# A change to a kernel

A Trainium2 kernel in raw Bass. Each change is traced through the code before it is run; then its result is given, and at the end why.

## The inputs

From the reference program:

~~~python
D_MODEL = 1024
BATCH = 1
SEQ = 256
DEPTH = 1
CONV_A_WIDTH = 512
CONV_A_K = 3
DN_HEADS = 8
DN_DK = 128
DN_DV = 128
DN_CONV_K = 5
CHUNK = 64
DN_QK = DN_HEADS * DN_DK
DN_VW = DN_HEADS * DN_DV
N_BRANCH = 2
D_FF = 2816
N_MOD = 9
EPS = 1e-6
SPLIT_SIZES = (
    CONV_A_WIDTH,
    CONV_A_WIDTH,
    CONV_A_WIDTH,
    2 * DN_QK + DN_VW,
    DN_VW,
    4 * DN_HEADS,
    N_BRANCH * D_MODEL,
)
IN_COLS = sum(SPLIT_SIZES)
SPLIT_OFFSETS = tuple(int(v) for v in np.cumsum(SPLIT_SIZES)[:-1])
DEPTH_2 = 2
N_MIXERS = 2
N_ATTN_LAYERS = (DEPTH_2 + 1) // 2
N_MLSTM_LAYERS = DEPTH_2 // 2
DA_HEADS = 8
DA_HEAD_DIM = 64
DA_V_DIM = 2 * DA_HEAD_DIM
DA_PROJ = 3 * DA_HEADS * 2 * DA_HEAD_DIM
Q_BLOCK = 128
REL_BUCKETS = 32
REL_MAX_DIST = 128
ML_HEADS = 4
ML_V_DIM = D_MODEL // ML_HEADS
ML_QK_DIM = ML_V_DIM // 2
ML_CHUNK = 64
CONV_WIDTH = 4
ML_QK_WIDTH = 2 * ML_HEADS * ML_QK_DIM
ML_V_WIDTH = ML_HEADS * ML_V_DIM
D_FF_2 = 4 * D_MODEL
_drawn_inputs = setup_inputs
def setup_inputs(seed=0):
    out = dict(first_inputs(seed))
    for name, value in second_inputs(seed + 1).items():
        if name != "x":
            out[name + "_2"] = value
    return out
def setup_inputs(seed=0):
    import zlib
    import numpy as np
    out = dict(_drawn_inputs(seed))
    spreads = {}
    factors = {'norm_ffn1': 4.169,
     'dn_norm': 8.0,
     'norm_ffn2': 7.014,
     'attn_lambda_q1_2': 8.0,
     'mlstm_norm_2': 2.844,
     'mlstm_b_i_2': 64.0,
     'mlstm_conv_b_2': 33.446,
     'mlstm_head_norm_2': 3.848}
    for name, (base, spread) in spreads.items():
        noise = np.random.default_rng([zlib.crc32(name.encode()), seed]).standard_normal(out[name].shape)
        drawn = base * np.exp(spread * noise) if base else spread * noise
        out[name] = __import__('jax').numpy.asarray(drawn.astype(out[name].dtype))
    for name, factor in factors.items():
        out[name] = (out[name] * factor).astype(out[name].dtype)
    return out
~~~

## The kernel

This version passes the check below. Parts that the changes do not touch are left out, as marked.

~~~python
from contextlib import ExitStack
import concourse.bass as bass
import numpy as np
from concourse import mybir
F32 = mybir.dt.float32
F32R = mybir.dt.float32r
ALU = mybir.AluOpType
ACT = mybir.ActivationFunctionType
AX = mybir.AxisListType
P = 128
S = 256
D = 1024
KD = D // P
# ... lines 14 to 19 left out
CH = 64
# ... lines 21 to 26 left out
ML_H = 4
SLAB = 256
SLOTS = 4
HALVES = 4
# ... lines 31 to 37 left out
def constants():
    r = np.arange(P)
    half, loc = r // CH, r % CH
# ... lines 41 to 78 left out
    after = np.where(k[None, :] >= q[:, None], 0.0, NEG)
# ... lines 80 to 88 left out
class Chain:
    def __init__(self, engine, sem):
        self.engine, self.sem, self.n = engine, sem, 0
    def link(self, instruction):
        instruction.then_inc(self.sem, 1)
        self.n += 1
        self.engine.wait_ge(self.sem, self.n)
class Follow:
    def __init__(self, engine, sem):
        self.engine, self.sem, self.n = engine, sem, {}
    def next(self, name, steps=1):
        self.n[name] = self.n.get(name, 0) + steps
        self.engine.wait_ge(self.sem(name), self.n[name])
class Plan:
    def __init__(self):
        self.slab, self.slabs, self.loads, self.sums, self.key = {}, [], [], {}, []
        self.uses, self.due = [0, 0, 0, 0], []
        self.shared, self.seen = {}, {0: 0, 1: 0, 10: 0}
    def weight(self, key, w, k0, nk, col, wide=False):
        self.slab[key] = len(self.slabs)
# ... lines 109 to 114 left out
        if key[0] in ("ada", "mod") and key[1] in APART:
            b = 5 if key[0] == "ada" else 6
            at = b - 4
        elif key in (("m0d", 0), ("m1d", 0)):
# ... lines 119 to 121 left out
        elif key[0] in PAIRED:
# ... lines 123 to 144 left out
    def bank(self, *key):
        return self.sums[key]
def make_plan(A):
    plan = Plan()
# ... lines 149 to 155 left out
    plan.ada(1, False, halves=(0,))
    plan.due = [("ada", 3)]
# ... lines 158 to 193 left out
    for kind, key in FIRST + FILL:
# ... lines 195 to 228 left out
    for kind, j in MSLABS:
# ... lines 230 to 238 left out
MSLABS = ([("mqk", 0), ("mqk", 2), ("mvo", 0), ("mqk", 1), ("mvo", 1), ("mqk", 3)]
          + [("mvo", j) for j in range(2, 8)])
# ... lines 241 to 247 left out
def with_ada(items, pairs):
    out = []
    for i, item in enumerate(items):
# ... lines 251 to 266 left out
def build(nc, A, out):
# ... lines 268 to 271 left out
    plan = make_plan(A)
# ... lines 273 to 276 left out
    with ctx:
# ... lines 278 to 280 left out
        w_hi = [at(f"w_hi{i}", [P, 4, SLAB], F32R, (32 + 4 * i) * KB) for i in range(HALVES)]
        w_lo = [at(f"w_lo{i}", [P, 4, SLAB], F32R, (48 + 4 * i) * KB) for i in range(HALVES)]
        hT = at("hT", [P, KD, S], F32, 64 * KB)
        u_hl = at("u_hl", [P, KD, 2, S], F32R, 72 * KB)
        u_hi, u_lo = u_hl[:, :, 0, :], u_hl[:, :, 1, :]
# ... lines 286 to 290 left out
        def sm(name, shape, dt=F32):
            nonlocal o
            x = at(name, shape, dt, o)
            o += (4 * int(np.prod(shape[1:])) + 31) // 32 * 32
            return x
        prm = sm("prm", [P, 3 * P])
        modc = sm("modc", [P, NMOD * KD])
        cact = sm("cact", [P, KD])
        cpad = sm("cpad", [P, KD, 32])
        gcol = sm("gcol", [P, 4 * KD])
        wg2g = sm("wg2g", [P, KD, 2 * ML_H])
        cc = sm("cc", [P, 4])
# ... lines 303 to 308 stand in the diff
        lamv = sm("lamv", [P, 4, 64])
        lam = sm("lam", [P, 8])
        stat = sm("stat", [P, 48])
        bif = sm("bif", [4, 2])
        wg2 = sm("wg2", [P, KD, 2 * ML_H])
        wba = sm("wba", [P, KD, 4 * HD])
        act_mark = sm("act_mark", [P, 1])
        big = (o + 31) // 32 * 32
        def cs(name):
            a, n = C_at[name]
            return cst[:, a:a + n]
# ... lines 320 to 327 left out
        sq2 = [at(f"sq2_{i}", [P, 2, S], F32, big + x * KB) for i, x in enumerate((70, 72, 74, 64))]
# ... lines 329 to 372 left out
        aT = [at(f"aT{i}", [P, 384], F32, big + x * KB) for i, x in enumerate((55, 80, 82, 84, 70, 71.5, 73, 74.5))]
# ... lines 374 to 382 left out
        vo = at("vo", [P, 16, S], F32, big + 8 * KB)
        vt3 = at("vt3", [P, 2, 8, P], F32, big + 24 * KB)
# ... lines 385 to 387 left out
        acol = at("acol", [P, 2, 2 * ML_H], F32, big + 50 * KB)
        ss2 = at("ss2", [P, 2 * ML_H], F32, big + 51 * KB)
        den2 = at("den2", [P, 2 * ML_H], F32, big + 51 * KB + 64)
        dsq2 = at("dsq2", [P, 2 * ML_H], F32, big + 51 * KB + 128)
# ... lines 392 to 402 left out
        def bank(i):
            return ps[i][:, :]
        def two_heads(b, part):
            return bank(b)[:, part * S:(part + 1) * S].rearrange("q (h c) -> q h c", h=2)
        def two(b):
            return bank(b).rearrange("p (k t) -> p k t", k=2)
        SEM = {}
        def s(name):
            if name not in SEM:
                SEM[name] = ctx.enter_context(nc.semaphore(name))
            return SEM[name]
        raw_loaded = [s(f"raw_loaded{r}") for r in range(SLOTS)]
        bank_free = {b: s(f"bank_free{b}") for b in (0, 1, 3, 5, 6, 10, 13)}
        halves_done = s("halves_done")
# ... lines 417 to 439 left out
        def kparts(nk):
            return (range(0, min(4, nk)), range(4, nk))
# ... lines 442 to 445 left out
        def raw_half(n, h):
# ... lines 447 to 450 left out
            ks = kparts(nk)[h]
# ... lines 452 to 456 left out
        def low_ready(n, h):
            if h:
                return s("lo_ready1"), sum(raw_half(m, 1)[1] for m in range(n + 1))
            if by_pool(n):
                return s("lo_ready_pool"), by_gpsimd.index(n) + 1
            return s("lo_ready0"), by_vector.index(n) + 1
# ... lines 463 to 474 left out
        LATE = NORMS[3:]
        MID = {"f1": 0, "f2": 11, "m0": 22, "m1": 38}
        @block.sync
        def _(sp):
            def load(i):
                kind, n = plan.loads[i]
                r = i % SLOTS
                if i >= SLOTS:
# ... lines 483 to 489 left out
                    else:
                        for h in range(2):
                            sem, count = low_ready(m, h)
                            sp.wait_ge(sem, count)
# ... lines 494 to 505 left out
            for i in range(len(plan.loads)):
# ... lines 507 to 514 left out
                if 17 <= i < 21:
                    j, n = i - 17, ("a_log_fwd", "a_log_bwd", "dt_bias_fwd", "dt_bias_bwd")[i - 17]
                    sp.dma_start(abc[:, j, :], A[n].broadcast_to([P, HD])).then_inc(s("abc_in"), 16)
                if 21 <= i < 25:
                    j, n = i - 21, ("q1", "q2", "k1", "k2")[i - 21]
                    sp.dma_start(lamv[:, j, :], A[f"attn_lambda_{n}_2"].broadcast_to([P, 64])).then_inc(s("small_in"), 16)
# ... lines 521 to 536 left out
        def _(pool):
            pool.memset(cpad, 0.0).then_inc(s("cpad_zero"), 1)
            for n in range(LAST + 1):
                for h in ((0, 1) if by_pool(n) else (1,)):
                    src, k = raw_half(n, h)
                    half = (2 * n + h) % HALVES
                    pool.wait_ge(hi_ready, 2 * n + h + 1)
                    for kt in range(k):
                        pool.tensor_tensor(w_lo[half][:, kt, :], src[:, kt, :], w_hi[half][:, kt, :].bitcast(F32),
                                           ALU.subtract).then_inc(low_ready(n, h)[0], 1)
                if plan.key[n][0] == "aqkv" and 4 <= AQKV.index(plan.key[n][1]) < 8:
# ... lines 548 to 553 left out
                    for k in (2 * c, 2 * c + 1):
                        pool.wait_ge(s("first_gain"), k + 1)
                        pool.tensor_tensor(hT[:, k, :], hT[:, k, :], rstd, ALU.mult).then_inc(s("first_h"), 1)
        @block.tensor
        def _(pe):
            def open_bank(*key):
                b, before = plan.bank(*key)
                if before:
                    pe.wait_ge(bank_free[b], before)
                for other, n in plan.shared.get(key, ()):
                    pe.wait_ge(bank_free[other], n)
                return b
            def ada_sums(p, halves=(0, 1)):
                b = open_bank("ada", p) if 0 in halves else plan.bank("ada", p)[0]
                for a in halves:
                    r = arrived(pe, ("ada", 2 * p + a))
                    for k in range(4):
                        mm = pe.matmul(bank(b)[32 * k:32 * k + 32, :], cpad[:, 4 * a + k, :], raw4[r][:, k, :],
                                       start=(a == 0), stop=(a == 1), skip_group_check=True)
                    mm.then_inc(s("ada_sums"), 1)
            def mod_sums(p):
                if p in BY_VECTOR:
                    pe.wait_ge(s("row_sums"), 2 * BY_VECTOR.index(p) + 2)
                else:
                    b, before = plan.bank("ada", p)
                    pe.wait_ge(bank_free[b], before + 1)
                b = open_bank("mod", p)
                for q in range(4):
                    x = row_at(p)[:, q * P:(q + 1) * P]
                    if p in BY_VECTOR:
                        mm = pe.matmul(bank(b)[:, q:q + 1], x, cs("ones")[:, 0:1], start=True, stop=True, skip_group_check=True)
# ... lines 585 to 590 stand in the diff
                sem, count = low_ready(n, h)
                ks = range(0, 4) if wide else kparts(nk)[h]
                if h == 0:
                    pe.wait_ge(sem, count)
                by_tile = ready and ready[2] == 1
                for m, kt in [(m, kt) for kt in ks for m in range(2)] if by_tile else [(m, kt) for m in range(2) for kt in ks]:
                    if m == 0 and kt in between:
                        between[kt]()
                    if m == 0 and h:
                        pe.wait_ge(sem, count - (ks.stop - 1 - kt))
                    if m == 0 and ready and kt % ready[2] == 0:
                        pe.wait_ge(ready[0], ready[1] + (k0 + kt) // ready[2] + 1)
                    x, y = (w[i][:, kt - ks.start, m * P:(m + 1) * P] for w in (w_hi, w_lo))
                    z = hl(k0 + kt)
                    if b >= 10:
                        o = bank(b - 10 + m)
                        pe.matmul(two(b - 10 + m), x, z, start=(first and kt == ks.start), stop=False,
                                  skip_group_check=True)
                        mm = pe.matmul(o[:, 0:S], y, z[:, 0, :], start=False, stop=(last and kt == ks.stop - 1),
                                       skip_group_check=True)
                        continue
                    for q, (a, c) in enumerate(((x, 0), (x, 1), (y, 0))):
                        mm = pe.matmul(bank(b)[:, m * S:(m + 1) * S], a, z[c] if type(z) is tuple else z[:, c, :],
                                       start=(first and m == 0 and kt == ks.start and q == 0),
                                       stop=(last and kt == ks.stop - 1 and q == 2), skip_group_check=True)
                mm.then_inc(halves_done, 1)
            U, MIDS = (lambda k: u_hl[:, k]), (lambda k: mid_hl[:, :, k])
            MH = lambda k: (m_hl[0][:, k, :], m_hl[1][:, k, :])
            def slab(key, group, hl, q=0, nq=1, ready=None):
                n = plan.slab[key]
                b = open_bank(*group) if q == 0 else plan.bank(*group)[0]
                half(n, 0, b, hl, q == 0, False, ready)
                half(n, 1, b, hl, False, q == nq - 1, ready)
            def u_ready(norm):
                return s("u_ready"), 8 * SPLIT.index(norm), 1
            def first_slab(ready):
# ... lines 627 to 629 left out
                half(n, 0, b, U, True, False, ready, between)
                warm(1)
                half(n, 1, b, U, False, True, ready)
            def warm(n):
                for _ in range(n):
                    pe.matmul(bank(7), cs("ident"), cst[:, 0:512], start=True, stop=True, skip_group_check=True)
            def squares(norm, tiles=(0, 1, 6, 7)):
# ... lines 637 to 639 left out
                for k in (0, 1) if norm in LATE[:-1] else tiles:
                    if k == 6:
                        pe.wait_ge(s("sq_ready"), 4 * v + 4)
                    last = k == (1 if norm in LATE[:-1] else 7)
                    if norm == "final2":
                        for t in range(2):
                            mm = pe.matmul(bank(2)[:, t:t + 1], uf[:, k, t * P:(t + 1) * P], cs("ones")[:, 0:1],
                                           start=(k == 0 and t == 0), stop=last, skip_group_check=True)
                        continue
                    mm = pe.matmul(bank(2)[:, 0:S], cs("ones"), uf[:, k, :], start=(k == 0), stop=last,
                                   skip_group_check=True)
                    if norm == "attn":
                        mm = pe.matmul(bank(2)[:, S:2 * S], cs("ones"), sq2[0][:, k, :], start=False, stop=last,
                                       skip_group_check=True)
                if 6 in tiles:
                    mm.then_inc(s("ss_ready"), 1)
            def ffn(name, norm, then):
                ups, downs, mods = ADA[name]
                ready = u_ready(norm)
                for i in range(11):
                    for t in range(2):
                        if (name, i, t) == ("f1", 0, 0):
                            first_slab(ready)
                        else:
                            slab((name, i, t), (name, i, t), U, ready=ready if i == 0 else None)
# ... lines 665 to 756 left out
            def mixer():
# ... lines 758 to 771 left out
                for b, key in ((5, ("ada", 13)), (6, ("mod", 13))):
                    pe.wait_ge(bank_free[b], plan.bank(*key)[1] + 1)
# ... lines 774 to 927 left out
            def attention():
                def evicted(j):
                    b, before = plan.bank("aqkv", j)
                    pe.wait_ge(bank_free[b], before + 1)
# ... lines 932 to 941 left out
                def values(g):
                    evicted(8 + g)
                    if g:
                        pe.wait_ge(s("a_v"), g)
                    for t in range(2):
                        for i in range(2):
                            mm = pe.transpose(bank(4)[:, (2 * t + i) * P:(2 * t + i + 1) * P],
                                              qa[:, 16 + 2 * g + i, t * P:(t + 1) * P], cs("ident"))
                    mm.then_inc(s("a_vT"), 1)
# ... lines 951 to 967 left out
                def out_turned(part):
                    pe.wait_ge(s("a_on"), part + 1)
                    for h in range(4):
                        for t in range(2):
                            mm = pe.transpose(bank(OUT_BANKS[part][h // 2])[:, (h % 2) * S + t * P:(h % 2) * S + (t + 1) * P],
                                              otm[:, t, 4 * part + h, :], cs("ident"))
                        if h % 2:
                            mm.then_inc(s("a_oT"), 1)
                def after(t):
# ... lines 977 to 998 left out
                    elif t == 18:
                        values(0)
# ... lines 1001 to 1004 left out
                    elif t == 20:
                        values(1)
# ... lines 1007 to 1011 left out
                    elif t == 22:
                        values(2)
                        out_turned(0)
                    elif t == 23:
                        product(4)
                        product(5)
                        values(3)
# ... lines 1019 to 1023 left out
                for i, j in enumerate(AQKV):
                    b = open_bank("aqkv", j)
                    for h in range(2):
                        half(plan.slab[("aqkv", j)], h, b, U, h == 0, h == 1, u_ready("attn") if i == 0 else None)
# ... lines 1028 to 1030 left out
                for part in range(2):
                    for c in range(4):
                        b = open_bank("ao", part, c // 2, c % 2)
                        half(plan.slab[("ao", part, c // 2)], c % 2, b, lambda k: a_hl[k // 4][:, k % 4], True, True,
                             (s("a_ready"), 0, 2))
                        if part == 0:
                            after(24 + c)
            def mlstm():
                def gates():
                    pe.wait_ge(s("wg_ready"), 1)
                    for kt in range(KD):
                        for g in range(2):
# ... lines 1043 to 1058 stand in the diff
                        for i, r in enumerate((4, 7)):
                            o = 384 + 8 * t + 4 * i
                            mm = pe.transpose(bank(3)[:, o:o + 4], rows2[0:4, r, t * P:(t + 1) * P], cs("ident")[0:4, 0:4])
                    mm.then_inc(s("m_acol"), 1)
                def rows(g):
                    pe.wait_ge(s("m_acol_in"), 1)
# ... lines 1065 to 1074 left out
                        pe.wait_ge(s("m_sc"), h - 1)
                        pe.wait_ge(s("m_r2"), 1)
                    pe.matmul(score[:, 0:S], qk2[:, 4 + h, 0:P], qk2[:, h, :], start=True, stop=True)
                    pe.matmul(score[:, S:S + P], qk2[:, 4 + h, P:S], qk2[:, h, P:S], start=True, stop=True)\
                        .then_inc(s("m_s"), 1)
# ... lines 1080 to 1086 stand in the diff
                    v = [vt3[:, t, 2 * h:2 * h + 2, :].rearrange("p m c -> p (m c)") for t in range(2)]
                    for out_c, v_c in ((lambda t: num[:, t * S:(t + 1) * S], v),
                                       (lambda t: den[:, 400 + t:401 + t], [cs("ones")[:, 0:1]] * 2)):
                        pe.matmul(out_c(0), x[:, 0:P], v_c[0], start=True, stop=True)
                        pe.matmul(out_c(1), x[:, P:S], v_c[0], start=True, stop=False)
                        mm = pe.matmul(out_c(1), x[:, S:S + P], v_c[1], start=False, stop=True)
# ... lines 1093 to 1103 stand in the diff
                            mm = pe.transpose(bank(MT[h])[:, m * S + t * P:m * S + (t + 1) * P],
                                              ytm[h % 2][:, t, m * P:(m + 1) * P], cs("ident"))
                    mm.then_inc(s("m_T"), 1)
                def after(t):
# ... lines 1108 to 1115 stand in the diff
                        rows(0)
# ... lines 1117 to 1136 stand in the diff
                        turned(0)
                        product(3)
                    elif t == 20:
                        turned(1)
                    elif t == 22:
                        turned(2)
                    elif t == 23:
                        turned(3)
# ... lines 1145 to 1151 stand in the diff
            warm(1)
            mixer()
            warm(3)
            ffn("f2", "ffn2", "attn")
            attention()
            mlp("m0", "mlp0", "mlstm")
            mlstm()
# ... lines 1159 to 1162 left out
        def _(act):
            chain = Chain(act, s("act_order"))
            link = chain.link
            def split_hi(n, h):
# ... lines 1167 to 1171 left out
                if t >= HALVES:
                    act.wait_ge(halves_done, t - HALVES + 1)
                src, k = raw_half(n, h)
                act.copy(w_hi[t % HALVES][:, 0:k, :], src).then_inc(hi_ready, 1)
# ... lines 1176 to 1178 left out
            def filled(key):
                act.wait_ge(halves_done, 2 * plan.slab[key] + 2)
            def low_out(key):
                b, before = plan.bank(*key)
                filled(key)
                for m in range(2):
                    op = act.copy(lowp[b != 10][:, m, :], two(b - 10 + m)[:, 1, :])
                op.then_inc(s(f"low_out{b}"), 1)
            def row_out(p):
# ... lines 1188 to 1191 left out
                act.copy(row_at(p), bank(b)).then_inc(bank_free[b], 1)
# ... lines 1193 to 1207 left out
            def shifted(name):
                first = 8 * SPLIT.index(name)
                shift = {"ffn1": 0, "mix": 3, "ffn2": 6}[name]
                for k in range(KD):
# ... lines 1212 to 1214 left out
                    if name == "ffn1" and k % 4 == 0:
                        b, before = plan.bank("mod", k // 4)
                        act.wait_ge(bank_free[b], before + 1)
# ... lines 1218 to 1220 left out
            def fresh(name, key, c):
                b, before = plan.bank(*key)
                act.wait_ge(bank_free[b], before + 1)
# ... lines 1224 to 1236 left out
            def ffn(name, norm_name, then):
# ... lines 1238 to 1243 left out
                def mid(i):
                    act.wait_ge(s("mid_f"), MID[name] + i + 1)
                    act.copy(mid_hi[:, 2 * i:2 * i + 2, :], mt).then_inc(s("mid_hi_ready"), 1)
                for i in range(11):
# ... lines 1248 to 1255 left out
                    act.wait_ge(bank_free[ba], before_a + 1)
# ... lines 1257 to 1269 left out
            def evict(key, dst, f=None):
                b, _ = plan.bank(*key)
                filled(key)
                op = act.copy(dst, two(b)) if f is None else act.activation(dst, two(b), f)
                op.then_inc(bank_free[b], 1)
# ... lines 1275 to 1320 left out
            def take(kind, key, after):
                if kind == "qkv":
# ... lines 1323 to 1327 left out
                    b, _ = plan.bank(kind, key)
# ... lines 1329 to 1333 left out
                    op.then_inc(bank_free[b], 1)
                elif kind == "c":
                    evict((kind, key), yaf[:, 2 * key:2 * key + 2, :])
                elif kind == "b":
                    b, before = plan.bank(kind, key)
                    act.wait_ge(bank_free[b], before + 1)
                    sl = slice(2 * key, 2 * key + 2)
                    act.copy(ya_hl[:, sl, 0, :], yaf[:, sl, :]).then_inc(s("ya_hi_ready"), 1)
# ... lines 1342 to 1379 left out
            def mixer():
# ... lines 1381 to 1384 left out
                for i in range(HEADSTART):
                    next(pieces)
                    if i == 0:
                        act.wait_ge(s("u_ready"), 8 * SPLIT.index("mix") + 8)
# ... lines 1389 to 1393 left out
                    if i == 9:
                        act.wait_ge(s("brow_out"), 16)
                        act.dma_start(bias_dram, bias_row.broadcast_to([P, 8 * 384])).then_inc(s("bias_copies"), 16)
# ... lines 1397 to 1410 left out
                    if i == 7:
                        act.wait_ge(s("g_ps"), 1)
                        act.copy(tk(TGS), bank(4)[:, 0:32]).then_inc(s("gs_ready"), 1)
# ... lines 1414 to 1441 left out
            def heads_hi(c):
                act.copy(u_hi[:, 4 * c:4 * c + 4, :], qkv[:, 4 * c:4 * c + 4, :]).then_inc(s("yb_hi_ready"), 1)
            def delta(hh, fill):
# ... lines 1445 to 1462 left out
                for j in range(2):
                    follow.next("d_pa")
                    act.copy(flat(amat[:, 2 * j:2 * j + 2]), bank(4 + j)).then_inc(s("d_ap"), 1)
# ... lines 1466 to 1470 left out
                for level in range(5):
                    for j in range(2):
                        follow.next("d_pa")
                        act.copy(flat(tmat[:, 2 * j:2 * j + 2]), bank(4 + j)).then_inc(s("d_ap"), 1)
# ... lines 1475 to 1510 left out
            def mlp(name, norm_name, then):
                first = MID[name]
                def mid(j):
                    act.wait_ge(s("mid_f"), first + j + 1)
                    act.copy(mid_hi[:, 2 * j:2 * j + 2, :], (mt, mt2)[j % 2]).then_inc(s("mid_hi_ready"), 1)
# ... lines 1516 to 1528 left out
            def attention():
# ... lines 1530 to 1539 left out
                def values(g):
                    act.wait_ge(s("a_vT"), g + 1)
                    act.copy(vt2[:, :, 2 * g:2 * g + 2, :], bank(4).rearrange("p (t h c) -> p t h c", t=2, h=2))\
                        .then_inc(s("a_v"), 1)
                def turned(h):
                    act.wait_ge(s("a_T"), h + 1)
                    act.copy(aT[h], bank(6)[:, 0:384]).then_inc(s("a_aT"), 1)
# ... lines 1547 to 1560 left out
                def high(part):
                    for b in range(2):
                        act.wait_ge(s("a_oT"), 2 * part + b + 1)
                        act.activation(a_hl[part][:, 2 * b:2 * b + 2, 0, :], two(OUT_BANKS[part][b]), ACT.Copy, scale=lam[:, 6:7])\
# ... lines 1565 to 1598 left out
                values(0)
# ... lines 1600 to 1605 left out
                values(1)
# ... lines 1607 to 1612 left out
                values(2)
# ... lines 1614 to 1616 left out
                values(3)
# ... lines 1618 to 1629 left out
            def mlstm():
                def silu2(e):
                    m = MSILU[e]
                    act.wait_ge(s("m_conv"), e + 1)
                    for k in range(2):
                        t = 2 * m + k
# ... lines 1636 to 1645 stand in the diff
                    act.activation(x[:, 0:S], x[:, 0:S], ACT.Exp, bias=acol[:, 0, h:h + 1])
                    act.activation(x[:, S:S + P], x[:, S:S + P], ACT.Exp, bias=acol[:, 1, h:h + 1])\
                        .then_inc(s("m_e"), 1)
                def sums(h):
                    act.wait_ge(s("m_num"), h + 1)
                    if h:
                        act.wait_ge(s("m_ss"), h)
                    for t in range(2):
                        op = act.activation(nsq[:, t, :], two(5 + h % 2)[:, t, :], ACT.Square,
# ... lines 1655 to 1660 left out
                def gate(h):
                    b, before = plan.bank("mvo", 4 + h)
                    act.wait_ge(bank_free[b], before + 1)
                    x = vo[:, 8 + 2 * h:10 + 2 * h, :]
                    act.activation(x, x, ACT.Sigmoid).then_inc(s("m_o"), 1)
                def high(h):
                    act.wait_ge(s("m_uf"), h + 1)
                    act.copy(m_hl[0][:, 2 * h:2 * h + 2, :], uf[:, 2 * h:2 * h + 2, :]).then_inc(s("m_uhi"), 1)
                first = plan.slab[MSLABS[0]]
                ahead(first)
                ahead(first + 1)
                norm("mlstm")
                silu2(0)
                ahead(first + 2)
                act.wait_ge(s("m_x"), 1)
                link(act.activation(rows2[:, 2, :], rows2[:, 2, :], ACT.Exp, scale=-1.0))
# ... lines 1677 to 1683 stand in the diff
                silu2(2)
                ahead(first + 5)
# ... lines 1686 to 1692 stand in the diff
                silu2(3)
# ... lines 1694 to 1704 stand in the diff
                sums(3)
                roots(1)
                gate(0)
                gate(1)
                ahead(first + 11)
# ... lines 1710 to 1720 left out
            mlp("m0", "mlp0", "mlstm")
            mlstm()
# ... lines 1723 to 1726 left out
            for t in range(2):
                act.wait_ge(s("y_T"), t + 1)
                act.activation(y_tm[:, 1, 512 * t:512 * t + 512], bank(4 + 2 * t), ACT.Copy, scale=rstd[:, 1:2])\
                    .then_inc(s(f"y_ready{t}"), 1)
        @block.vector
        def _(dve):
# ... lines 1733 to 1739 left out
            def ahead(n):
# ... lines 1741 to 1743 left out
                half = (2 * n + 2) % HALVES
                dve.wait_ge(hi_ready, 2 * n + 3)
                dve.tensor_tensor(w_lo[half][:, 0:k, :], src, w_hi[half][:, 0:k, :].bitcast(F32), sub)\
                    .then_inc(low_ready(n + 1, 0)[0], 1)
            def filled(key):
                dve.wait_ge(halves_done, 2 * plan.slab[key] + 2)
            def mod_out(p):
# ... lines 1751 to 1756 left out
                dve.tensor_tensor(m, x, prm[:, B_ADA + 4 * p:B_ADA + 4 * p + 4], add).then_inc(bank_free[b], 1)
                dve.wait_ge(bank_free[b], before + 1)
# ... lines 1759 to 1799 left out
            def low(name, c):
# ... lines 1801 to 1804 left out
                op.then_inc(s("u_ready"), 2)
            def scaled(g, k):
                dve.scalar_tensor_tensor(uf[:, k, :], hT[:, k, :], g[:, k:k + 1], rstd, mul, mul).then_inc(s("uf_ready"), 1)
            def shifted_low(name, k):
                dve.wait_ge(s("u_hi_ready"), 8 * SPLIT.index(name) + k + 1)
                dve.scalar_tensor_tensor(u_lo[:, k, :], uf[:, k, :], mod_at(MODS[name])[:, k:k + 1],
                                         u_hi[:, k, :].bitcast(F32), add, sub).then_inc(s("u_ready"), 1)
# ... lines 1812 to 1826 left out
            def total(key, dst):
# ... lines 1828 to 1831 left out
                op.then_inc(bank_free[b], 1)
                dve.wait_ge(bank_free[b], before + 1)
            def residual(key, c, then, gate=None, factor=None):
# ... lines 1835 to 1853 left out
                op.then_inc(bank_free[b], 1)
                dve.wait_ge(bank_free[b], before + 1)
# ... lines 1856 to 1930 left out
            def take(kind, key, low):
# ... lines 1932 to 1937 left out
                if kind == "qkv":
                    hh, j = key
                    n = 6 * hh + j
                    dve.wait_ge(bank_free[b], before + 1)
# ... lines 1942 to 1944 left out
                elif kind == "v":
                    bc, before_c = plan.bank("c", key)
                    dve.wait_ge(bank_free[bc], before_c + 1)
                    filled((kind, key))
                    sl = slice(2 * key, 2 * key + 2)
                    dve.tensor_tensor(cv[:, sl, 1:1 + S], yaf[:, sl, :], two(b), mul).then_inc(bank_free[b], 1)
                    dve.wait_ge(bank_free[b], before + 1)
                elif kind == "b":
                    filled((kind, key))
                    y = yaf[:, 2 * key:2 * key + 2, :]
                    dve.tensor_tensor(y, y, two(b), mul).then_inc(bank_free[b], 1)
                    return key
                return None
            def ya_out(j, h):
                b, before = plan.bank("ga", 2 * j + h)
                dve.wait_ge(bank_free[b], before + 1)
                b, before = plan.bank("ya", j, h)
                dve.wait_ge(halves_done, 2 * plan.slab[("ya", j)] + h + 1)
                y = yao[j][:, 2 * h:2 * h + 2, :]
                dve.tensor_tensor(y, y, two(b), mul).then_inc(bank_free[b], 1)
# ... lines 1965 to 2030 left out
            def mixer():
# ... lines 2032 to 2070 left out
                for j in range(4):
# ... lines 2072 to 2075 left out
                    dve.tensor_tensor(mt, gb[j // 2][:, sl, :], two(b), mul).then_inc(bank_free[b], 1)
                    dve.wait_ge(bank_free[b], before + 1)
# ... lines 2078 to 2088 left out
            def gates():
# ... lines 2090 to 2099 left out
                for src, dst in ((TG, TGN), (TB, TBN)):
                    for side, rows in enumerate(SIDES):
# ... lines 2102 to 2105 left out
                        last = dve.tensor_copy(y[:, 3, :], x[:, 0, 1 - side, :])
                last.then_inc(s("g_ready"), 1)
# ... lines 2108 to 2132 left out
            def delta(hh, fill):
# ... lines 2134 to 2160 left out
                dve.tensor_tensor(flat(bmat), over(cs("identc"), 4 * HG), flat(tmpc), sub).then_inc(s("d_dp"), 1)
# ... lines 2162 to 2199 left out
                for n in range(4):
# ... lines 2201 to 2215 left out
                    else:
                        follow.next("d_pd")
                        for g in range(2):
                            hs2 = slice(2 * g, 2 * g + 2)
                            dve.tensor_tensor(vns[:, hs2], two_heads(4 + g, 0),
                                              t4(TB)[:, n, hs2, None].broadcast_to([P, 2, P]), mul).then_inc(s("d_dp"), 1)
# ... lines 2222 to 2261 left out
                for j in (2 * hh, 2 * hh + 1):
                    b, before = plan.bank("z", j)
                    dve.wait_ge(bank_free[b], before + 1)
# ... lines 2265 to 2314 left out
            def evict(key, dst, r):
                b, _ = plan.bank(*key)
                filled(key)
                return dve.tensor_tensor(dst, two(b), r[:, None, :].broadcast_to([P, 2, S]), mul).then_inc(bank_free[b], 1)
            def attention():
# ... lines 2320 to 2340 left out
                def combine(h):
# ... lines 2342 to 2349 left out
                    for blk, (o, n) in enumerate(((256, 128), (0, 256))):
                        op = dve.scalar_tensor_tensor(a[:, o:o + n], x[:, 1, o:o + n], r[:, 2 + blk:3 + blk], x[:, 0, o:o + n], mul, add)
                    op.then_inc(s("a_comb"), 1)
                def normed(part):
# ... lines 2354 to 2356 left out
                    for t in range(2):
                        x = otm[:, t, 4 * part:4 * part + 4, :]
                        op = dve.tensor_tensor(x, x, r[:, t, :, None].broadcast_to([P, 4, P]), mul)
                    op.then_inc(s("a_on"), 1)
                def lows(part):
                    for b in range(2):
                        dve.wait_ge(s("a_uhi"), 2 * part + b + 1)
                        x = a_hl[part][:, 2 * b:2 * b + 2]
                        dve.scalar_tensor_tensor(x[:, :, 1, :], two(OUT_BANKS[part][b]), lam[:, 6:7], x[:, :, 0, :].bitcast(F32), mul, sub)\
# ... lines 2366 to 2373 left out
                dve.reciprocal(rstd, rms).then_inc(s("first_rstd"), 1)
# ... lines 2375 to 2402 left out
                g2 = prm[:, NRM["mlstm"]:NRM["mlstm"] + KD]
                dve.tensor_tensor(wg2g, wg2, g2[:, :, None].broadcast_to([P, KD, 2 * ML_H]), mul)\
                    .then_inc(s("wg_ready"), 1)
                lows(0)
                def added(part, c, then):
                    dve.wait_ge(halves_done, 2 * plan.slab[("ao", part, c // 2)] + c % 2 + 1)
# ... lines 2409 to 2425 left out
                        summed("mlp0", c - 1)
            def mlstm():
                IG, X, T, LF, AR, CM, NCM, EM, ONE = range(9)
                row = lambda k: rows2[0:4, k, :]
                def take(i):
# ... lines 2431 to 2436 stand in the diff
                    b, before = plan.bank("mqk", MSILU[e])
                    dve.wait_ge(bank_free[b], before + 1)
                    if e >= 2:
                        dve.wait_ge(s("m_qk"), e - 1)
                    for t in range(4):
# ... lines 2442 to 2449 left out
                def logits():
                    dve.wait_ge(s("m_gates"), 1)
                    dve.tensor_tensor(row(IG), bank(3)[0:4, 0:S], rstd[0:4, :], mul)
                    link(dve.tensor_tensor(row(X), bank(3)[32:36, 0:S], rstd[32:36, :], mul))
# ... lines 2454 to 2468 left out
                    dve.tensor_tensor(x[:, 0:S], rowp, cs2("after"), add)
                    dve.tensor_tensor(x[:, S:S + P], rowp[:, P:S], cs2("after")[:, 0:P], add).then_inc(s("m_d"), 1)
# ... lines 2471 to 2491 left out
                def normed(g):
# ... lines 2493 to 2495 left out
                    for h in (2 * g, 2 * g + 1):
                        if h >= 2:
                            dve.wait_ge(s("m_T"), h - 1)
                        dve.tensor_tensor(ytm[h % 2], two(5 + h % 2),
                                          root2[:, 2 * h:2 * h + 2, None].broadcast_to([P, 2, S]), mul).then_inc(s("m_y"), 1)
                def gated(h):
                    dve.wait_ge(s("m_T"), h + 1)
                    dve.wait_ge(s("m_o"), h + 1)
                    for m in range(2):
                        k = 2 * h + m
                        op = dve.scalar_tensor_tensor(uf[:, k, :], two(MT[h])[:, m, :], prm[:, HEAD_NORM + k:HEAD_NORM + k + 1],
                                                      vo[:, 8 + k, :], mul, mul)
# ... lines 2508 to 2516 left out
                first = plan.slab[MSLABS[0]]
                ahead(first)
                summed("mlstm", 3)
# ... lines 2520 to 2578 left out
            dve.reciprocal(rstd[:, 0:2], rms[:, 0:2]).then_inc(s("r_ready"), 1)
# ... lines 2580 to 2603 left out
~~~

## The check

Each version is built for the chip and then run in the instruction-level simulator with its race detector on. The run must end, and the outputs must be finite and agree with the reference within bounds. A version can fail by a data race, a semaphore race, a deadlock, NaN or inf, wrong values, a read of memory that it has not written, or a refusal by the build. The simulator fills memory that was never written with NaN and refuses most reads of bytes that still belong to an earlier tile.

## Change 1, to the kernel above

~~~diff
--- before.py
+++ after.py
@@ -303,6 +303,7 @@
         abc = sm("abc", [P, 4, HD])
         rms = sm("rms", [P, S])
         rstd = sm("rstd", [P, S])
+        rcol = sm("rcol", [P, 2])
         sil = sm("sil", [P, 2, S])
         mt = sm("mt", [P, 2, S])
         relt = sm("relt", [P, 8])
@@ -585,6 +586,21 @@
                     else:
                         mm = pe.transpose(bank(b)[:, q * P:(q + 1) * P], x, cs("ident"))
                 mm.then_inc(s("mod_sums"), 1)
+            def token_half(n, h, b, first, last):
+                i = (2 * n + h) % HALVES
+                sem, count = low_ready(n, h)
+                ks = kparts(plan.slabs[n][2])[h]
+                if h == 0:
+                    pe.wait_ge(sem, count)
+                for t, kt in [(t, kt) for t in range(2) for kt in ks]:
+                    if t == 0 and h:
+                        pe.wait_ge(sem, count - (ks.stop - 1 - kt))
+                    x, y = (w[i][:, kt - ks.start, :] for w in (w_hi, w_lo))
+                    for q, (c, z) in enumerate(((0, x), (0, y), (1, x))):
+                        mm = pe.matmul(bank(b)[:, t * S:(t + 1) * S], u_hl[:, kt, c, t * P:(t + 1) * P], z,
+                                       start=(first and t == 0 and kt == ks.start and q == 0),
+                                       stop=(last and kt == ks.stop - 1 and q == 2), skip_group_check=True)
+                mm.then_inc(halves_done, 1)
             def half(n, h, b, hl, first, last, ready=None, between={}):
                 w, k0, nk, col, wide = plan.slabs[n]
                 i = (2 * n + h) % HALVES
@@ -1043,16 +1059,15 @@
                             mm = pe.matmul(bank(3)[32 * g:32 * g + 4, 0:S], wg2g[:, kt, 4 * g:4 * g + 4], hT[:, kt, :],
                                            start=(kt == 0), stop=(kt == KD - 1))
                     mm.then_inc(s("m_gates"), 1)
-                def values(h):
-                    b, before = plan.bank("mvo", h)
+                def evicted(key):
+                    b, before = plan.bank(*key)
                     pe.wait_ge(bank_free[b], before + 1)
-                    if h:
-                        pe.wait_ge(s("m_v"), h)
+                def factor_column():
+                    evicted(MSLABS[0])
                     for t in range(2):
-                        for i in range(2):
-                            mm = pe.transpose(bank(7)[:, (2 * t + i) * P:(2 * t + i + 1) * P],
-                                              vo[:, 2 * h + i, t * P:(t + 1) * P], cs("ident"))
-                    mm.then_inc(s("m_vT"), 1)
+                        mm = pe.matmul(bank(7)[:, t:t + 1], rstd[:, t * P:(t + 1) * P], cs("ident")[:, 0:1],
+                                       start=True, stop=True)
+                    mm.then_inc(s("m_col"), 1)
                 def cols():
                     pe.wait_ge(s("m_m"), 1)
                     for t in range(2):
@@ -1080,7 +1095,7 @@
                 def product(h):
                     num, den = bank(5 + h % 2), bank(4 - h % 2)
                     pe.wait_ge(s("m_sc"), h + 1)
-                    pe.wait_ge(s("m_v"), h + 1)
+                    evicted(("mvo", h))
                     if h >= 2:
                         pe.wait_ge(s("m_y"), h - 1)
                     x = sct[h % 2]
@@ -1093,11 +1108,9 @@
                     mm.then_inc(s("m_num"), 1)
                 def turned(h):
                     pe.wait_ge(s("m_y"), h + 1)
-                    if h == 0:
-                        pe.wait_ge(s("m_v"), ML_H)
-                    elif h == 1:
+                    if h == 1:
                         pe.wait_ge(s("m_d"), ML_H)
-                    else:
+                    elif h:
                         pe.wait_ge(s("m_sc"), h + 1)
                     for m in range(2):
                         for t in range(2):
@@ -1108,8 +1121,8 @@
                     if t == 1:
                         squares("mlstm")
                         gates()
-                    elif t == 7:
-                        values(0)
+                    elif t == 4:
+                        factor_column()
                     elif t == 8:
                         cols()
                     elif t == 9:
@@ -1117,20 +1130,15 @@
                         scores(0)
                     elif t == 10:
                         scores(1)
-                    elif t == 11:
-                        values(1)
                     elif t == 12:
                         product(0)
                     elif t == 13:
                         product(1)
                     elif t == 15:
-                        values(2)
                         rows(1)
                         scores(2)
                     elif t == 16:
                         scores(3)
-                    elif t == 17:
-                        values(3)
                     elif t == 18:
                         product(2)
                     elif t == 19:
@@ -1145,7 +1153,10 @@
                 for i, key in enumerate(MSLABS):
                     b = open_bank(*key)
                     for h in range(2):
-                        half(plan.slab[key], h, b, U, h == 0, h == 1, u_ready("mlstm") if i == 0 else None)
+                        if key[0] == "mvo" and key[1] < 4:
+                            token_half(plan.slab[key], h, b, h == 0, h == 1)
+                        else:
+                            half(plan.slab[key], h, b, U, h == 0, h == 1, u_ready("mlstm") if i == 0 else None)
                         after(2 * i + h)
                 columns("mo", 4, lambda k: MH(k), (s("m_ready"), 0, 2), then="mlp1")
             ffn("f1", "ffn1", "mix")
@@ -1636,10 +1647,6 @@
                         op = act.activation(qk2[:, t, :], cac2[e % 2][:, k, :], ACT.Silu,
                                             bias=prm[:, CONV2_B + t:CONV2_B + t + 1])
                     op.then_inc(s("m_qk"), 1)
-                def values(h):
-                    act.wait_ge(s("m_vT"), h + 1)
-                    act.copy(vt3[:, :, 2 * h:2 * h + 2, :], bank(7).rearrange("p (t m c) -> p t m c", t=2, m=2))\
-                        .then_inc(s("m_v"), 1)
                 def exps(h):
                     act.wait_ge(s("m_d"), h + 1)
                     x = ex2[h % 2]
@@ -1677,7 +1684,6 @@
                 act.activation(rows2[:, 2, :], rows2[:, 2, :], ACT.Ln, bias=cc[0:4, 2:3]).then_inc(s("m_ln"), 1)
                 ahead(first + 3)
                 silu2(1)
-                values(0)
                 ahead(first + 4)
                 act.wait_ge(s("m_acol"), 1)
                 act.copy(acol, bank(3)[:, 384:400].rearrange("p (t h) -> p t h", t=2)).then_inc(s("m_acol_in"), 1)
@@ -1686,7 +1692,6 @@
                 exps(0)
                 act.wait_ge(s("m_acol_in"), 1)
                 act.activation(acol[:, :, 4:8], acol[:, :, 4:8], ACT.Exp, scale=-1.0).then_inc(s("m_em"), 1)
-                values(1)
                 exps(1)
                 ahead(first + 6)
                 sums(0)
@@ -1694,11 +1699,9 @@
                 sums(1)
                 ahead(first + 7)
                 roots(0)
-                values(2)
                 ahead(first + 8)
                 exps(2)
                 exps(3)
-                values(3)
                 ahead(first + 9)
                 sums(2)
                 ahead(first + 10)
@@ -2431,6 +2434,14 @@
                     kind, j = MSLABS[i]
                     if kind == "mqk":
                         evict((kind, j), pad2[MSILU.index(j) % 2][:, :, 3:3 + S], rstd)
+                    elif j < 4:
+                        if j == 0:
+                            dve.wait_ge(s("m_col"), 1)
+                            link(dve.tensor_copy(rcol, bank(7)[:, 0:2]))
+                        b, _ = plan.bank(kind, j)
+                        filled((kind, j))
+                        dve.tensor_tensor(vt3[:, :, 2 * j:2 * j + 2, :].rearrange("p t m c -> p t (m c)"), two(b),
+                                          rcol[:, :, None].broadcast_to([P, 2, S]), mul).then_inc(bank_free[b], 1)
                     else:
                         evict((kind, j), vo[:, 2 * j:2 * j + 2, :], rstd)
                 def conv2(e):
~~~

### Trace

1. The hunks in order.
 - `rcol` [P, 2] F32, a new small SBUF tile, 32 bytes.
 - `token_half`: PE matmuls with `u_hl` stationary and `w_hi`/`w_lo` moving, into `bank(b)`, incrementing `halves_done`.
 - PE `values` goes; `evicted(key)` and `factor_column` (bank 7, reads `rstd`, increments `m_col`) come.
 - `product` waits on `bank_free` instead of `m_v`.
 - `turned(0)` loses its `m_v` wait.
 - The `after` table loses four `values` calls and gains `factor_column` at t = 4.
 - The slab loop sends `mvo` 0..3 to `token_half`.
 - ACT loses `values`, with its `m_vT` wait and `m_v` increment.
 - DVE `take` writes `vt3` straight from PSUM with `rcol`.

2. Shapes in `token_half`. The stationary operand `u_hl[:, kt, c, t*P:(t+1)*P]` is [128, 128] F32R. The moving operand `w[i][:, kt - ks.start, :]` is [128, 256] F32R. The output `bank(b)[:, t*S:(t+1)*S]` is [128, 256] fp32, 1 KiB of a 2 KiB bank. Contraction is over channels, the result is token by column, and 256 columns fit one bank. Both operands were already F32R matmul operands with their roles swapped.

3. Are the three products the same? Old: (x, hi), (x, lo), (y, hi), with x the high weight. New: `((0, x), (0, y), (1, x))`, that is hi·hi, hi·w_lo, lo·w_hi. The set is equal.

4. Accumulation flags. `start` is true once: h = 0, t = 0, kt = 0, q = 0. The Trainium skill's PSUM page says that such a first matmul clears the written bits of the whole 2 KiB bank on the quadrants written, and that a later matmul overwrites where a bit is clear. So t = 1, kt = 0 overwrites columns 256..511 and later ones add. In half 1, `first` is false, so no second clear occurs. `stop` falls on kt = 7, q = 2 for both t. This settles the flags.

5. Waits inside `token_half`. For h = 0, `pe.wait_ge(sem, count)` covers all low tiles, and a low tile is made from the high tile. For h = 1, ks = 4..7, kt = 4 waits count - 3 and kt = 7 waits count; the t = 0 pass covers all four before t = 1. `u_hl` readiness is awaited by i = 0, whose `half` gets `u_ready("mlstm")` through both halves (kt 0..7), and `mvo` 0 is i = 2 on the same queue. Slot reuse still counts one `halves_done` per half.

6. Could the `mvo` slabs be wide or in paired banks, where `bank(b)` would be wrong? The plan lines are left out. The old `evict` read these slabs through `two(b)`, which indexes `ps[b]` directly, so b is a plain bank number.

7. `factor_column`. Output [m, t] = sum over k of `rstd[k, t*128 + m]` times `ident[k, 0]` = `rstd[0, t*128 + m]`. `evict` multiplies by `rstd` along the free axis on every partition, and `rstd` comes from a ones-matmul norm, so row 0 holds every token's factor. Column t on partition m is token t*128 + m, which matches the bank's token layout. The second `start=True` clears bits, not column 0's data.

8. Is `rstd` written before PE reads it? `evicted(MSLABS[0])` waits for the `bank_free` increment of `("mqk", 0)`, attached to the DVE multiply that itself reads `rstd`. A later rewrite of `rstd` by DVE follows the wait on `m_col`.

9. Deadlock at t = 4? PE goes on after i = 2, h = 0 only once `take(0)` is done. `take(0)` needs `mqk` 0 filled (t = 1) and the squares, also issued at t = 1. On ACT, `silu2(0)` precedes `ahead(first + 2)` and needs `m_conv` 1, which follows `take(0)`; what slab first + 2 needs comes from `ahead(first + 1)`, before that. DVE `take(2)` then waits for `m_col` at t = 4 and `filled` at t = 5, and PE needs nothing from `take(2)` to get there. No cycle appears in the printed lines; DVE's own call order is left out.

10. Bank 7. PE writes it at t = 4, and DVE reads it under `m_col` >= 1. The next printed mlstm writer is `turned(0)` if `MT[0]` is 7, as its old `m_v` wait suggests. Its remaining wait `m_y` >= 1 comes from `normed`, later on DVE than `link(dve.tensor_copy(rcol, bank(7)[:, 0:2]))`, and `link` waits for that copy to complete. The read therefore finishes before the transposes. Earlier users of bank 7 include `warm` on PE itself. Readers left out would belong to earlier phases.

11. DVE write to `vt3`. The view `vt3[:, :, 2j:2j+2, :]` merges m (stride 128) and c (stride 1) into 256; `two(b)` is [P, 2, 256]; `rcol` is broadcast to [P, 2, 256]. There is one PSUM input, which the skill's PSUM page allows. Column m*128 + c of slab j lands at `vt3[:, t, 2j + m, c]`, as the old transposes did. `rcol` is written at j = 0, and MSLABS meets `mvo` 0 first, so j = 1..3 read finished bytes.

12. `product(h)`'s new wait. `bank_free` before + 1 is attached to the `vt3` write of j = h, so PE sees it landed. Positions: product(0) at t = 12 needs i = 2; product(1) at 13 needs i = 4; product(2) at 18 needs i = 6, filled at t = 13; product(3) at 19 needs i = 7, filled at t = 15. The old `values` calls waited for the same evictions at t = 7, 11, 15 and 17, so none of these waits asks DVE for anything earlier than before.

13. `vt3` is now written earlier, near t = 5. Could an older tenant of big+24..32 KB still be read? `filled` waits for PE through t = 5, so previous PE reads are done. The `vo` write it replaces sat in the neighbouring tile at the same point. The remaining layout lines are left out. `vo[:, 0:8]` is now unwritten, and printed readers (`gate`, `gated`) start at index 8.

14. Removed ACT waits. `m_v` is awaited in printed code only in `product` and `turned`, both edited; `m_vT` only in the removed function. `exps(2)` still waits on `m_d`, `sums` on `m_num`. DVE's reuse of `sct[0]` comes after the score result at t = 15, which PE issues after product(0), and matmuls complete in order.

15. Space grows by 32 bytes and later offsets stay aligned to 32.

16. Weighing: no fault follows from the printed lines. The riskiest new access is the `rcol` read of bank 7 against `turned(0)`, closed by `link` and `pe.wait_ge(s("m_y"), h + 1)`; next is `vt3` written earlier, covered by `filled`. The remaining doubt is the left-out layout and DVE call order. The forecast is a pass.

Verdict before the run: it passes the check (chance of passing: 85 in 100).

### Result

The version passed the check.

## Why change 1 passed

A near version deadlocked:

~~~text
DeadlockException: Deadlock detected!
simulate(): machine quiescent with 32 timeline(s) still parked — deadlock:
  core 0 I-11831: parked on SemWait { wait: SyncWait { sync_type: semaphore, id: 186, ant_name: Some("m_v"), wait_mode: sem_ge_imm, wait_value: Some(4), wait_reg: None }, receive_overhead_ns: 29 }
  core 0 I-15595: parked on SemWait { wait: SyncWait { sync_type: semaphore, id: 182, ant_name: Some("m_num"), wait_mode: sem_ge_imm, wait_value: Some(4), wait_reg: None }, receive_overhead_ns: 4 }
[cut]
~~~

From that version to this one:

~~~diff
--- before.py
+++ after.py
@@ -1109,9 +1109,7 @@
                 def turned(h):
                     pe.wait_ge(s("m_y"), h + 1)
-                    if h == 0:
-                        pe.wait_ge(s("m_v"), ML_H)
-                    elif h == 1:
+                    if h == 1:
                         pe.wait_ge(s("m_d"), ML_H)
-                    else:
+                    elif h:
                         pe.wait_ge(s("m_sc"), h + 1)
                     for m in range(2):
~~~

The place that could most easily have broken is a wait whose increments the change deletes. ACT's `values` held the only printed `.then_inc(s("m_v"), 1)`. With it gone, `m_v` gets no increment in the printed code, so every wait on it must go as well.

The near version kept `pe.wait_ge(s("m_v"), ML_H)` in `turned(0)`; ML_H is 4, and the message shows `m_v` parked at `wait_value: Some(4)`. `turned(0)` stands directly before `product(3)` on PE. The fourth `m_num` increment comes from `product(3)`, so `sums(3)` likely is the instruction parked on `m_num` at 4. The message does not name engines.

The passing version starts at `if h == 1:`, so `turned(0)` waits on `m_y` alone. Dropping the wait is safe for bank 7 too. Its new reader, the DVE copy into `rcol`, is held by `link` before the `vt3` multiply. That multiply's `bank_free` increment releases `product(0)` through `evicted(("mvo", h))`, ahead of `m_y`.

The rule, that a semaphore wait needs enough remaining increments, comes from the code and the message.

The trace in hindsight. The forecast was right. Steps 10 and 14 decide it: the remaining `m_y` wait orders bank 7, and no `m_v` wait is left.

Step 14 is false in one detail: "only in `product` and `turned`". The removed PE `values` also had `pe.wait_ge(s("m_v"), h)`; all three are gone.

Step 5's "covers all low tiles" is not shown for a slab with `by_pool(n)`: there the printed Pool loop increments once per tile while the count is `by_gpsimd.index(n) + 1`. Step 9's ACT `ahead`, step 10's `MT[0]`, and step 14's `sct` writer rest on left-out lines.

The pass settles, for the simulator, the doubts about layout and DVE call order; nothing was run on a chip.

To carry over. When a change deletes the instruction that increments a semaphore, list every wait on that semaphore, conditional branches included, and check for each one kept that enough increments remain and for each one dropped that the accesses it guarded are still ordered or are gone too.
